# A change to a kernel

A Trainium2 kernel in Tile for eight cores. Each change is traced through the code before it is run; then its result is given, and at the end why.

## The inputs

From the reference program:

~~~python
D_MODEL = 1024
BATCH = 1
SEQ = 512
DEPTH = 1
N_MEM = 256
D_MIX = D_MODEL
POOL_WIDTH = D_MIX // 2
POOL_WINDOWS = (2, 4, 8, 16)
POOL_GROUPS = len(POOL_WINDOWS)
POOL_GROUP_DIM = POOL_WIDTH // POOL_GROUPS
SGU_WIDTH = D_MIX - POOL_WIDTH
SGU_HEADS = 4
SGU_HEAD_DIM = SGU_WIDTH // SGU_HEADS
CHUNK = 128
D_IN_PROJ = POOL_WIDTH + 2 * SGU_WIDTH
XATTN_HEADS = 4
XATTN_HEAD_DIM = D_MODEL // XATTN_HEADS
D_FF = 2816
CONV_WIDTH = 3
EPS = 1e-6
ATTN_HEADS = 8
HEAD_DIM = 64
ATTN_WIDTH = ATTN_HEADS * HEAD_DIM
CONV_WIDTH_2 = D_MODEL - ATTN_WIDTH
CONV_KERNEL = 31
FFN_KERNEL = 3
BLOCK_Q = 128
IN_WIDTH = 3 * ATTN_WIDTH + 2 * CONV_WIDTH_2
_drawn_inputs = setup_float32
def setup_float32(seed=0):
    out = dict(first_inputs(seed))
    for name, value in second_inputs(seed + 1).items():
        if name != "x":
            out[name + "_2"] = value
    return out
def setup_float32(seed=0):
    import zlib
    import numpy as np
    out = dict(_drawn_inputs(seed))
    spreads = {}
    factors = {'sgu_g': 3.735,
     'sgu_b': 2.856,
     'norm_xattn_g': 8.0,
     'mem_norm_g': 7.955,
     'conv_b': 4.377,
     'norm1_g_2': 5.606,
     'q_norm_g_2': 8.0,
     'k_norm_g_2': 8.0,
     'conv_dw_b_2': 8.0,
     'conv_ln_g_2': 24.484,
     'conv_ln_b_2': 47.431,
     'norm2_g_2': 5.4,
     'ffn_dw_b_2': 31.167,
     'norm_ffn_g': 3.893}
    for name, (base, spread) in spreads.items():
        noise = np.random.default_rng([zlib.crc32(name.encode()), seed]).standard_normal(out[name].shape)
        drawn = base * np.exp(spread * noise) if base else spread * noise
        out[name] = __import__('jax').numpy.asarray(drawn.astype(out[name].dtype))
    for name, factor in factors.items():
        out[name] = (out[name] * factor).astype(out[name].dtype)
    return out
def setup_inputs():
    return {k: jnp.asarray(v).astype(jnp.bfloat16) for k, v in setup_float32(0).items()}
~~~

## The kernel

This version passes the check below. Parts that the changes do not touch are left out, as marked.

~~~python
import numpy as np
import ml_dtypes
import concourse.bass as bass
from concourse import mybir
BF = mybir.dt.bfloat16
F16 = mybir.dt.float16
F32 = mybir.dt.float32
I32 = mybir.dt.int32
A = mybir.ActivationFunctionType
O = mybir.AluOpType
AX = mybir.AxisListType
G = [list(range(8))]
EPS = 1e-6
C8 = ("core_a", "core_b", "hbm")
def input_shard_spec():
    return {
        "wk": (None, None, C8),
# ... lines 18 to 21 left out
def _tables():
    core = np.zeros((8, 257), np.float32)
    for c in range(8):
        core[c, 0] = 0.0 if c == 0 else 1.0
        t = np.arange(64) + 64 * c
        for g, w in enumerate((2, 4, 8, 16)):
            core[c, 1 + 64 * g:65 + 64 * g] = 1.0 / np.minimum(t + 1, w)
# ... lines 29 to 46 stand in the diff
        tc.psum_pool(name="ps", bufs=8) as pp,
    ):
        r_kv = [sb.tile([128, 8, 256], F16, name=f"r_kv{i}") for i in range(3)]
        r_x3 = sb.tile([128, 8, 64], F16, name="r_x3")
        r_h = [sb.tile([128, 2048], F16, name=f"r_h{i}") for i in range(2)]
        r_rs = sb.tile([128, 8, 64], F16, name="r_rs")
# ... lines 53 to 57 left out
        with tc.collective(replica_groups=G, shared_outs=[t[64:128] if t is r_cv else t[:] for t in allr], sems=30) as cc:
            sems = list(cc.sems)
            def gather(dst, src, pat=None):
# ... lines 61 to 64 left out
                inc = cc.remote_dma_broadcast_einops(dst, src, remote_sem=sem, repeat=pat)
                cc.wait_inc(sem, inc, acquire=[dst])
            def alltoall(dst, src):
                n = len(src.shape)
                f = " ".join("abcd"[: n - 2])
                sem = sems.pop()
# ... lines 71 to 77 stand in the diff
        self._tc, self._eng = tc, eng
    def __getattr__(self, name):
        f = getattr(self._eng, name)
        if not callable(f):
            return f
        def call(*a, **k):
            i = f(*a, **k)
            if i is not None and hasattr(i, "ins"):
# ... lines 86 to 92 stand in the diff
    def psum(shape, dt=F32):
        return pp.tile(shape, dt, name="bank", tag="bank")
    def mm(o, l, r, s, e, pin=False, **k):
        i = PE.matmul(o, lhsT=l, rhs=r, start=s, stop=e, **k)
    def pin(i):
        return i
    p1cm = tc.sbuf_pool(name="p1", bufs=1)
    p1 = p1cm.__enter__()
    pid = nc.sync.partition_id()
    par = pid % 2
    x = ins["x"][0]
    rows = lambda ap, f=128: ap.rearrange("(k f) -> k f", f=f)
    w_in = [sb.tile([128, 8, 512], BF, name=f"w_in{i}") for i in range(3)]
    w_v, w_p, w_u = w_in
    def load_in(eng, i, k0, k1):
        c = (1024, 0, 512)[i]
        eng.dma_start(out=w_in[i][:, k0:k1, :],
                      in_=ins["w_in"][0, 128 * k0:128 * k1, c:c + 512].rearrange("(k p) f -> p k f", p=128))
    load_in(S, 1, 0, 2)
    onesb = sb.tile([128, 128], BF, name="onesb")
    V.memset(onesb[:], 1.0)
    wz = sb.tile([128, 512], BF, name="wz")
    V.memset(wz[:], 0.0)
    onesf = sb.tile([128, 128], F32, name="onesf")
# ... lines 117 to 124 stand in the diff
    S.activation(t_gelu[:], onesf[:, 0:1], A.Gelu, scale=0.0)
    load_in(S, 0, 0, 4)
    load_in(S, 0, 4, 8)
    xa = p1.tile([128, 1024], BF, name="xa")
    xh = p1.tile([16, 1024], BF, name="xh")
    Q.dma_start(out=xa[0:64, :], in_=x[bass.ds(pid * 64, 64), :])
    Q.dma_start(out=xa[64:128, :], in_=x[bass.ds((pid // 2) * 128 + (1 - par) * 64, 64), :])
    Q.dma_start(out=xh[:], in_=x[bass.ds(((pid + 7) % 8) * 64 + 48, 16), :])
    load_in(Q, 1, 4, 8)
    load_in(Q, 2, 0, 4)
    load_in(Q, 2, 4, 8)
# ... lines 136 to 142 stand in the diff
    corer = p1.tile([1, 257], F32, name="corer")
    P.dma_start(out=corer[:], in_=d_core[bass.ds(ppid, 1), :])
    swt = p1.tile([64, 4, 128], BF, name="swt")
    sw = ins["sgu_w"][0]
    P.dma_start(out=swt[:, :, 0:64], in_=sw[:, bass.ds(ppar * 64, 64), bass.ds(ppar * 64, 64)].rearrange("h t s -> t h s"))
    P.dma_start(out=swt[:, :, 64:128], in_=sw[:, bass.ds(ppar * 64, 64), bass.ds((1 - ppar) * 64, 64)].rearrange("h t s -> t h s"))
    mskt = p1.tile([64, 128], BF, name="mskt")
    P.dma_start(out=mskt[:], in_=d_mask[bass.ds(ppar, 1), :, :].rearrange("o t s -> (o t) s"))
    sgb = p1.tile([128, 4, 64], BF, name="sgb")
    sgbr = p1.tile([1, 4, 64], BF, name="sgbr")
    P.dma_start(out=sgbr[:], in_=ins["sgu_b"][0:1, :, bass.ds(ppar * 64, 64)])
    pw = p1.tile([128, 4, 128], BF, name="pw")
    P.dma_start(out=pw[:], in_=ins["pool_w"][0].rearrange("g c d -> c g d"))
    va1 = sb.tile([34, 128], BF, name="va1")
    V.memset(va1[:], 0.0)
    vb = sb.tile([33, 128], BF, name="vb")
    V.memset(vb[:], 0.0)
    cvt = cv = sb.tile([4, 3, 384], BF, name="cv")
# ... lines 161 to 167 stand in the diff
        (va1[33:34, 0:64], ins["k_norm_g_2"][0:1, :]),
        (cv[0:3, 0:2, 0:352], ins["conv_w"][0].rearrange("k (g f) -> k g f", g=2)[:, :, c352]),
# ... lines 170 to 181 stand in the diff
            o, i = small.pop(0)
            Q.dma_start(out=o, in_=i)
    memt = p1.tile([128, 2, 1024], BF, name="memt")
    Q.dma_start(out=memt[:], in_=ins["mem"][0].rearrange("(b p) f -> p b f", p=128))
    g_mem = p1.tile([128, 8], BF, name="g_mem")
    Q.dma_start(out=g_mem[:], in_=ins["mem_norm_g"][0].rearrange("(p k) -> p k", p=128))
    g_mem = g_mem[:]
    w_k = p1.tile([128, 8, 128], BF, name="w_k")
# ... lines 190 to 203 stand in the diff
    some(len(small))
    def load_up(up, i):
        src = lambda g: ins[up][0, :, bass.ds(pid * 352 + g * 2816, 352)].rearrange("(k p) f -> p k f", p=128)
        if i == 0:
            wt_ = sb.tile([128, 2, 8, 352], BF, name="wu0", tag="w_out")
            wl_ = wt_[:, 1]
            Q.dma_start(out=wt_[:, 0], in_=src(0))
            def late(h, ap):
                V.tensor_copy(wl_[0:1, 4 * h, 0:1], ap)
                Q.dma_start(out=wl_[:, 4 * h:4 * h + 4], in_=src(1)[:, 4 * h:4 * h + 4])
# ... lines 214 to 217 left out
        for g in range(2):
            Q.dma_start(out=wu[g][:], in_=src(g))
        return [t[:] for t in wu]
    def load_dn(dn, i):
        wd = sb.tile([128, 3, 1024], BF, name=f"wd{i}", tag=["w_in2", "wd1"][i])
        V.tensor_copy(wd[0:1, 0:3, 0:1], (r_m if i else r_rs)[0:1, 0, 0:3].unsqueeze(2))
        Q.dma_start(out=wd[:, 0:2, :], in_=ins[dn][0, 0:256, :].rearrange("(k p) f -> p k f", p=128))
        Q.dma_start(out=wd[0:96, 2, :], in_=ins[dn][0, 256:352, :])
        return wd
    def after_ag(ap, src=None):
        if src is not None:
            V.tensor_copy(ap, src.broadcast_to(list(ap.shape)) if len(ap.shape) == 2 else src.unsqueeze(2).broadcast_to(list(ap.shape)))
            return
        V.tensor_copy(ap, r_rs[0:1, 0, 0:ap.shape[1]].unsqueeze(2) if len(ap.shape) == 3 else r_rs[0:1, 0, 0:1])
    identh = sb.tile([128, 128], F16, name="identh")
    identf = sb.tile([128, 128], F32, name="identf")
    V.tensor_copy(identh[:], identb)
# ... lines 235 to 241 stand in the diff
    onesh = sb.tile([128, 128], F16, name="onesh")
    V.memset(onesh[:], 1.0)
    def mm_(o, l, r, s, e):
        return PE.matmul(o, lhsT=l, rhs=r, start=s, stop=e)
    def warm(n):
        t = psum([128, 512])
        for i in range(n):
            (mm_(t[:], onesb[:], wz[:], True, True))
# ... lines 250 to 254 left out
    def powr(dst, m):
        P.tensor_tensor(dst, m, mhalf[0:m.shape[0], 0:m.shape[1]], op=O.pow)
    def inv_row(dst, col, scale, rows=slice(0, 128), hot=0):
        m, r = (wk.tile([64, 1], F32, name=f"ir_{c}") for c in "mr")
        d = wk.tile([64, 64], F32, name="ir_d")
        V.tensor_scalar(out=m[:], in0=col, scalar1=scale, scalar2=EPS, op0=O.mult, op1=O.add)
        powr(r[:], m[:])
        V.tensor_scalar(out=d[:], in0=identf[0:64, 0:64], scalar1=r[:, 0:1], scalar2=None, op0=O.mult)
        def spread():
            warm(hot)
            pb = psum([128, 64])
            mm(pb[rows, :], onesf[0:64, rows], d[:], True, True)
            V.tensor_copy(dst, pb[rows, :])
        return spread
    def bc(ap, n):
        return ap.unsqueeze(2).broadcast_to([ap.shape[0], ap.shape[1], n])
    def bcm(ap, k):
        return ap.unsqueeze(1).broadcast_to([ap.shape[0], k, ap.shape[1]])
    def pair(pool, name, n=64, dt=F32, tag=None):
        return [pool.tile([128, 4, n], dt, name=f"{name}{i}", tag=f"{tag or name}{i}") for i in range(2)]
    def table(func, after):
        t = wk.tile([128, 1], F32, name="tbl")
        S.activation(t[0:after.shape[0]], after[:, 0:1], func, scale=0.0)
# ... lines 278 to 283 left out
    warm(8)
    pva = psum([128, 8], BF)
    PE.transpose(pva[:], va[:], identb[0:8, 0:8])
    warm(3)
    pxa = [psum([128, 4, 128], BF) for _ in range(2)]
    for k in range(8):
        PE.transpose(pxa[k // 4][:, k % 4, :], xa[:, 128 * k:128 * k + 128], identb)
    pxh = psum([128, 8, 16], BF)
    for k in range(8):
        PE.transpose(pxh[:, k, :], xh[:, 128 * k:128 * k + 128], identb[0:16, 0:16])
    pcr = psum([128, 257])
    mm(pcr[:], onesf[0:1, :], corer[:], True, True)
    warm(2)
    V.tensor_copy(ga[:, 0:8], pva[:])
    x32 = pair(p1, "x32", 80)
    x80 = pair(p1, "x80", 80)
    xgh = pair(p1, "xgh", 144, F16)
    xgl = pair(p1, "xgl", 80, F16)
    xT = [t[:, :, 16:80] for t in x80]
    for i in range(2):
        V.tensor_tensor(xgh[i][:, :, 16:144], pxa[i][:], bc(g_mix[:, hsl(i)], 128), op=O.mult)
        V.tensor_tensor(xgh[i][:, :, 0:16], pxh[:, hsl(i)], bc(g_mix[:, hsl(i)], 16), op=O.mult)
    S.activation(junk[:], xa[:], A.Square, accum_out=ssa[:, 0:1])
    for i in range(2):
        S.copy(xT[i], pxa[i][:, :, 0:64])
        S.copy(x80[i][:, :, 0:16], pxh[:, hsl(i)])
    S.activation(junk[0:16, :], xh[:], A.Square, accum_out=ssa[0:16, 1:2])
    V.tensor_copy(core[:], pcr[:])
    P.tensor_tensor(x32[0][:], x80[0][:], bc(g_mix[:, hsl(0)], 80), op=O.mult)
    P.tensor_tensor(xgl[0][:], x32[0][:], xgh[0][:, :, 0:80], op=O.subtract)
    V.tensor_tensor(x32[1][:], x80[1][:], bc(g_mix[:, hsl(1)], 80), op=O.mult)
    mrs = sb.tile([128, 2], F32, name="mrs")
    V.tensor_scalar(out=mrs[:], in0=ssa[:], scalar1=1.0 / 1024, scalar2=EPS, op0=O.mult, op1=O.add)
    powr(rsa[:], mrs[:])
    V.tensor_tensor(xgl[1][:], x32[1][:], xgh[1][:, :, 0:80], op=O.subtract)
    V.tensor_scalar(out=rsa[0:16, 1:2], in0=rsa[0:16, 1:2], scalar1=core[0:16, 0:1], scalar2=None, op0=O.mult)
    dg = p1.tile([128, 80], F32, name="dg")
    V.tensor_scalar(out=dg[0:64, 16:80], in0=identf[0:64, 0:64], scalar1=rsa[0:64, 0:1], scalar2=None, op0=O.mult)
    V.tensor_scalar(out=dg[0:16, 0:16], in0=identf[0:16, 0:16], scalar1=rsa[0:16, 1:2], scalar2=None, op0=O.mult)
# ... lines 323 to 325 left out
    def feat(ps, w, ts, kh, c0, first, last):
        for m in range(4):
            for i, t in enumerate(ts):
                for k in range(4):
                    mm(ps[:, m, :], w[:, 4 * kh + k, 128 * m:128 * m + 128], t[kh][:, k, c0:80],
                       first and m == 0 and i == 0 and k == 0, last and i == len(ts) - 1 and k == 3, skip_group_check=True)
    def tokv(kh):
        for k in range(4):
            mm(pv[:], xgh[kh][:, k, 16:144], w_v[:, 4 * kh + k, :], kh == 0 and k == 0, kh == 1 and k == 3)
# ... lines 335 to 340 left out
    mm(prb[:, 16:80], onesf[0:64, :], dg[0:64, 16:80], True, True)
    mm(prb[:, 0:16], onesf[0:16, :], dg[0:16, 0:16], True, True)
# ... lines 343 to 347 left out
    V.tensor_tensor(p32[:], ppp[:], bcm(rb[:], 4), op=O.mult)
    V.tensor_tensor(swt[:], swt[:], bcm(mskt[:], 4), op=O.mult)
    feat(pu, w_u, (xgh, xgl), 1, 16, False, True)
    psw = psum([128, 4, 64], BF)
    for h in range(4):
        PE.transpose(psw[:, h, :], swt[:, h, :], identb[0:64, 0:64])
    swT = p1.tile([128, 4, 64], BF, name="swT")
    psg = psum([128, 4, 64])
    mm(psg[:], onesb[0:1, :], sgbr[:], True, True)
    pvx = psum([128, 16], BF)
    PE.transpose(pvx[:], vx[:], identb[0:16, 0:16])
    vg = p1.tile([128, 512], F32, name="vg")
    S.activation(vg[:], pv[:], A.Gelu, scale=rsa[:, 0:1])
# ... lines 361 to 366 left out
    V.tensor_scalar(out=rvm[:], in0=mv[:, 1:2], scalar1=1.0, scalar2=EPS, op0=O.mult, op1=O.add)
# ... lines 368 to 370 left out
    P.tensor_tensor(s2[:, :, 1:80], p32[:, :, 1:80], p32[:, :, 0:79], op=O.add)
    P.tensor_tensor(s4[:, 1:4, 3:80], s2[:, 1:4, 3:80], s2[:, 1:4, 1:78], op=O.add)
    P.tensor_tensor(s8[:, 2:4, 7:80], s4[:, 2:4, 7:80], s4[:, 2:4, 3:76], op=O.add)
    d32 = p1.tile([128, 4, 64], F32, name="d32")
    inv = core[:, 1:257].rearrange("p (g t) -> p g t", g=4)
    powr(rv[:], rvm[:])
    P.tensor_tensor(d32[:, 3, :], s8[:, 3, 16:80], s8[:, 3, 8:72], op=O.add)
    for g, t in enumerate((s2, s4, s8, None)):
        P.tensor_tensor(d32[:, g, :], d32[:, 3, :] if t is None else t[:, g, 16:80], inv[:, g, :], op=O.mult)
    P.tensor_tensor(d32[:], d32[:], p32[:, :, 16:80], op=O.subtract)
    nmv = sb.tile([128, 1], F32, name="nmv")
    V.scalar_tensor_tensor(out=nmv[:], in0=mv[:, 0:1], scalar=-1.0, in1=rv[:], op0=O.mult, op1=O.mult)
    vh = p1.tile([128, 512], F16, name="vh")
    vl = p1.tile([128, 512], F16, name="vl")
    S.activation(vh[:], vg[:], A.Identity, scale=rv[:, 0:1], bias=nmv[:, 0:1])
    vn = p1.tile([128, 512], F32, name="vn")
    V.tensor_scalar(out=vn[:], in0=vg[:], scalar1=rv[:, 0:1], scalar2=nmv[:, 0:1], op0=O.mult, op1=O.add)
    V.tensor_copy(swT[:], psw[:])
    V.tensor_tensor(vl[:], vn[:], vh[:], op=O.subtract)
    u32 = p1.tile([128, 4, 64], F32, name="u32")
    V.tensor_tensor(u32[:], pu[:], bcm(rb[:, 16:80], 4), op=O.mult)
    S.activation(u32[:], u32[:], A.Gelu)
# ... lines 393 to 396 left out
    V.tensor_tensor(ug[:], u32[:], bc(sgu_g, 64), op=O.mult)
    V.tensor_tensor(ub[:], u32[:], sgb[:], op=O.mult)
    pz = psum([128, 4, 64])
    for h in range(4):
        mm(pz[:, h, :], vh[:, 128 * h:128 * h + 128], swT[:, h, :], True, False)
        mm(pz[:, h, :], vl[:, 128 * h:128 * h + 128], swT[:, h, :], False, True)
    ssm = sb.tile([128, 2], F32, name="ssm")
    rsm = sb.tile([128, 2], F32, name="rsm")
    memT = pair(p1, "memT", 256, BF)
    pms = []
    for i in range(2):
        pm = psum([128, 4, 256], BF)
        for k in range(4):
# ... lines 410 to 415 stand in the diff
    dh = p1.tile([128, 4, 64], F16, name="dh")
    dl = p1.tile([128, 4, 64], F16, name="dl")
    S.copy(dh[:], d32[:])
    V.tensor_tensor(dl[:], d32[:], dh[:], op=O.subtract)
    V.tensor_tensor(y32[1][:], pz[:], ug[:], op=O.mult)
    V.tensor_tensor(y32[1][:], y32[1][:], ub[:], op=O.add)
    S.activation(junk[:], memt[:, 0, :], A.Square, accum_out=ssm[:, 0:1])
    S.copy(yh[1][:], y32[1][:])
    pyp = psum([128, 4, 64])
    for g in range(4):
        mm(pyp[:, g, :], pw[:, g, :], dh[:, g, :], True, False)
        mm(pyp[:, g, :], pw[:, g, :], dl[:, g, :], False, True)
    V.tensor_tensor(y32[0][:], pyp[:], bc(pscale, 64), op=O.mult)
# ... lines 429 to 434 stand in the diff
    wkh = p1.tile([128, 8, 128], F16, name="wkh")
# ... lines 436 to 441 stand in the diff
    def resid(ps, hi_, lo_, banks=(0, 1)):
        for i in banks:
            mm(ps[i][:], identh[:], hi_[i][:], True, False, skip_group_check=True)
            mm(ps[i][:], identh[:], lo_[i][:], False, False, skip_group_check=True)
    def wsel(w, k):
        return w[k // 4][:, k % 4, :] if isinstance(w, list) else w[:, k, :]
    def proj_half(ps, w, kh, acts, ms=range(8), first=True, ks=range(4)):
        for m in ms:
            for ai, act in enumerate(acts):
                for k in ks:
                    mm(ps[m // 4][:, m % 4, :], wsel(w, 4 * kh + k)[:, 128 * m:128 * m + 128], act[kh][:, k, :],
                       first and kh == 0 and m % 4 == 0 and ai == 0 and k == 0, kh == 1 and ai == len(acts) - 1 and k == 3,
                       skip_group_check=True)
    def proj_late(ps, w, acts):
        for ks in ((0, 1), (2, 3)):
            proj_half(ps, w, 1, acts, ks=ks)
    mrm = sb.tile([128, 2], F32, name="mrm")
# ... lines 459 to 464 stand in the diff
    proj_half(ph, w_out, 0, (yh, yl))
    proj_late(ph, w_out, (yh, yl))
    dgm = p1.tile([128, 2, 128], F32, name="dgm")
    prm = psum([128, 2, 128])
    for b in range(2):
        V.tensor_scalar(out=dgm[:, b], in0=identf[:], scalar1=rsm[:, b:b + 1], scalar2=None, op0=O.mult)
    pk = psum([128, 256])
    for t in (wkh, wkl):
        for i in range(8):
            mm(pk[:], t[:, i, :], memT[i // 4][:, i % 4, :], t is wkh and i == 0, t is wkl and i == 7, skip_group_check=True)
    for b in range(2):
        mm(prm[:, b], onesf[:], dgm[:, b], True, True)
    h1 = pair(p1, "h1")
    t32 = pair(p1, "t32")
    ah = pair(p1, "ah", 64, F16)
    al = pair(p1, "al", 64, F16)
    sq = pair(p1, "sq", 64, BF)
    for i in range(2):
        V.tensor_tensor(h1[i][:], ph[i][:], xT[i], op=O.add)
        V.tensor_tensor(t32[i][:], h1[i][:], bc(g_xa[:, hsl(i)], 64), op=O.mult)
        S.copy(ah[i][:], t32[i][:])
    for i in range(2):
        V.tensor_tensor(al[i][:], t32[i][:], ah[i][:], op=O.subtract)
    rmb = p1.tile([128, 256], F32, name="rmb")
    V.tensor_copy(rmb[:], prm[:].rearrange("p b t -> p (b t)"))
    V.tensor_tensor(s_kv[0][:], pk[:], rmb[:], op=O.mult)
    gather(r_kv[0][:], s_kv[0][:])
    h1h = pair(p1, "h1h", 64, F16)
    h1l = pair(p1, "h1l", 64, F16)
    for i in range(2):
        S.activation(sq[i][:], h1[i][:], A.Square)
    for i in range(2):
# ... lines 497 to 562 stand in the diff
    rse = [sb.tile([128, 1], F32, name=f"rse{i}") for i in range(2)]
    e16 = [p1.tile([128, 256], F16, name=f"e16{i}") for i in range(2)]
    prT = [p1.tile([128, 2, 128], F16, name=f"prT{i}") for i in range(2)]
    oh = pair(p1, "oh", 64, F16)
    pscs = [psum([128, 256]) for _ in range(2)]
    for hp in range(2):
        n = 0
        for qa, ko in ((qh, 0), (ql, 0)):
            for d in range(2):
                for hh in range(2):
                    kt = 2 * (2 * hp + hh) + d
                    mm(pscs[hp][64 * hh:64 * hh + 64, :], qa[hp][:, kt % 4, :], r_kv[ko][:, kt, :], n == 0, n == 3)
                n += 1
    pva1 = psum([128, 34], BF)
    PE.transpose(pva1[:], va1[:], identb[0:34, 0:34])
# ... lines 578 to 588 stand in the diff
        for b in range(2):
            PE.transpose(ppt[:, b, :], e16[hp][:, 128 * b:128 * b + 128], identh[:])
        (V.tensor_copy if hp == 0 else S.copy)(prT[hp][:], ppt[:])
        resid(pw_, h1h, h1l, (hp,))
    for hp in range(2):
        po = psum([128, 4, 64])
        for hh in range(2):
            for d in range(2):
                kt = 2 * hh + d
                for b in range(2):
                    mm(po[:, kt, :], r_kv[2][:, 4 * hp + kt, 128 * b:128 * b + 128],
                       prT[hp][:, b, 64 * hh:64 * hh + 64], b == 0, b == 1)
# ... lines 601 to 606 stand in the diff
    gqk = gqk[:, 0:1]
    proj_half(pw_, w_o, 0, (oh,), first=False)
    proj_late(pw_, w_o, (oh,))
    W = (128, 128, 96)
    def send_act(i, pool, ps, g):
        qs, s = pair(pool, f"sc{i}", 64, BF), pair(pool, f"s_h{i}", 64, F16)
        V.tensor_tensor(s[0][:], ps[0][:], bc(g[:, hsl(0)], 64), op=O.mult)
        gather(rh2[0], s[0][:], "R p k t -> S p k R t")
        for hf in range(2):
            S.activation(qs[hf][:], ps[hf][:], A.Square)
        V.tensor_tensor(s[1][:], ps[1][:], bc(g[:, hsl(1)], 64), op=O.mult)
        gather(rh2[1], s[1][:], "R p k t -> S p k R t")
# ... lines 619 to 624 left out
    def send_rs(i, qs, hot):
        warm(hot)
        ps = psum([64, 1])
        for hf in range(2):
            for k in range(4):
                mm(ps[:], qs[hf][:, k, :], onesb[:, 0:1], hf == 0 and k == 0, hf == 1 and k == 3)
        s_rs = p2.tile([128, 64], F16, name=f"s_rs{i}")
        inv_row(s_rs[:], ps[:], 1.0 / 1024, hot=3)()
        gather(r_rs[:], s_rs[:])
        return s_rs
    hs = [p2.tile([128, 514], F16, name=f"hs{i}") for i in range(4)]
    for t in hs:
        P.memset(t[:, 0:2], 0.0)
    def ffn(i, wu, wd, first, done):
        rr = r_rs
        rbc = rr[:].rearrange("p r t -> p (r t)")
        def conv(h_, t, w, j, g):
            c = gc[0:w, 3 * g + j]
            V.tensor_scalar(out=t[0:w], in0=h_[0:w, 2:514], scalar1=c[:, 2:3], scalar2=c[:, 3:4], op0=O.mult, op1=O.add)
            yield
            for k in (1, 0):
                V.scalar_tensor_tensor(out=t[0:w], in0=h_[0:w, k:k + 512], scalar=c[:, k:k + 1], in1=t[0:w],
                                       op0=O.mult, op1=O.add)
                yield
        def conv_ap(h_, t, w, j, g):
            c = gc[0:w, 3 * g + j]
            pin(S.activation(t[0:w], h_[0:w, 2:514], A.Identity, scale=c[:, 2:3], bias=c[:, 3:4]))
            for k in (1, 0):
                u = wk.tile([128, 512], F16, name=f"cu{k}")
                pin(S.activation(u[0:w], h_[0:w, k:k + 512], A.Copy, scale=c[:, k:k + 1]))
                P.tensor_tensor(t[0:w], t[0:w], u[0:w], op=O.add)
        act, late = [], []
        pus = [[psum([128, 512]) for _ in range(2)] for _ in range(2)]
        def up1(j, g, kh):
            for k in range(4):
                mm(pus[j][g][0:W[j], :], wu[g][:, 4 * kh + k, 128 * j:128 * j + W[j]], rh2[kh][:, k],
# ... lines 661 to 664 left out
        for j in range(3):
# ... lines 666 to 679 left out
            if j == 2:
                c = gc[0:w, j]
                S.activation(tg[0:w], hg_[0:w, 2:514], A.Identity, scale=c[:, 2:3], bias=c[:, 3:4])
                u = [wk.tile([128, 512], F16, name=f"cu{k}") for k in range(2)]
                for k in (1, 0):
                    S.activation(u[k][0:w], hg_[0:w, k:k + 512], A.Copy, scale=c[:, k:k + 1])
# ... lines 686 to 690 left out
                for k in (1, 0):
                    V.tensor_tensor(tg[0:w], tg[0:w], u[k][0:w], op=O.add)
                S.activation(tg[0:w], tg[0:w], A.Silu)
                next(steps)
            else:
                list(conv(hg_, tg, w, j, 0))
                S.activation(tg[0:w], tg[0:w], A.Silu)
# ... lines 698 to 707 left out
        def down(m, j):
            w = W[j]
            mm(pd[m][:], wd[0:w, j, 128 * m:128 * m + 128], act[j][0:w], j == 0, j == 2, pin=True)
# ... lines 711 to 714 left out
        for m in range(8):
            for j in range(2 if m < n else 0, 3):
                down(m, j)
            if m % 2:
                pin(V.tensor_copy(sd[m // 2][:, :, 1, :], pd[m][:]))
                alltoall(r_dn[m // 2][:], sd[m // 2][:])
            else:
                pin(S.copy(sd[m // 2][:, :, 0, :], pd[m][:]))
        for pc_ in range(4):
# ... lines 724 to 729 stand in the diff
        S.copy(h2h[i][:], pw_[i][:])
        V.tensor_tensor(h2l[i][:], pw_[i][:], h2h[i][:], op=O.subtract)
    wd1 = load_dn("w_down", 0)
    w_i2 = sb.tile([128, 8, 5, 64], BF, name="w_i2")
    after_ag(w_i2[0:1, 0, 0, 0:1])
    for g in range(5):
        Q.dma_start(out=w_i2[:, :, g, :], in_=ins["w_in_2"][0, :, bass.ds(pid * 64 + g * 512, 64)].rearrange("(k p) f -> p k f", p=128))
# ... lines 737 to 739 left out
    Q.dma_start(out=w_o2[0:64], in_=ins["w_out_2"][0, 0:512, :].rearrange("(k p) f -> p k f", p=64))
    Q.dma_start(out=w_o2[64:128], in_=ins["w_out_2"][0, 512:1024, :].rearrange("(k p) f -> p k f", p=64))
# ... lines 742 to 747 left out
    h3 = pair(p2, "h3")
    hg = pair(p2, "hg")
    x2 = pair(p2, "x2")
    q2 = pair(p2, "q2", 64, BF)
    def reduce1(pc_, rd):
        if pc_ == 0:
            resid(res, h2h, h2l)
        for r in range(8):
            mm(res[pc_ // 2][:, 2 * (pc_ % 2):2 * (pc_ % 2) + 2, :], identh[:], rd[:, r], False, r == 7, skip_group_check=True)
        warm(1)
        if pc_ % 2:
            i = pc_ // 2
            s = p2.tile([128, 4, 64], F16, name=f"s_h1{i}")
            V.tensor_tensor(s[:], res[i][:], bc(gg[:, hsl(i)], 64), op=O.mult)
            gather(rh2[i], s[:], "R p k t -> S p k R t")
            S.activation(q2[i][:], res[i][:], A.Square)
            S.copy(h3[i][:], res[i][:])
    ffn(0, wu1, wd1, True, reduce1)
    pcl = psum([128, 2])
    def sums(i):
        for d in range(2):
            for k in range(4):
                mm(pcl[64 * d:64 * d + 64, :], q2[i][:, k, :], g1s[:, 4 * i + k, :], i == 0 and k == 0, i == 1 and k == 3,
                   skip_group_check=True)
    def in2(ps, kh, g0, n, bs=range(4)):
        for b in bs:
            for k in range(4):
                mm(ps[b // 2][:, b % 2], r_h[kh][:, 512 * k + 128 * b:512 * k + 128 * b + 128],
# ... lines 776 to 780 left out
    warm(2)
# ... lines 782 to 791 left out
    V.tensor_scalar(out=am[:], in0=pcl[:, 0:1], scalar1=1.0 / 1024, scalar2=EPS, op0=O.mult, op1=O.add)
    V.tensor_copy(mf[:], am[0:64])
    V.scalar_tensor_tensor(out=am[:], in0=am[:], scalar=EPS * 1024, in1=pcl[:, 1:2], op0=O.mult, op1=O.add)
    s_m = p2.tile([128, 8], F32, name="s_m")
    V.memset(s_m[:, 2:8], 0.0)
    V.tensor_scalar(out=s_m[:, 1:2], in0=am[:], scalar1=1.0 / 1024, scalar2=None, op0=O.mult)
    powr(s_m[:, 0:1], s_m[:, 1:2])
    gather(r_m[:], s_m[:])
    powr(rfc[:], mf[:])
    dgf = p2.tile([64, 64], F32, name="dgf")
    P.tensor_scalar(out=dgf[:], in0=identf[0:64, 0:64], scalar1=rfc[:, 0:1], scalar2=None, op0=O.mult)
# ... lines 803 to 808 left out
    V.tensor_scalar(out=rhalf[:], in0=rcol[:, 0, :], scalar1=0.5, scalar2=None, op0=O.mult)
    for i in range(2):
        P.tensor_tensor(hg[i][:], h3[i][:], bc(g_fin[:, hsl(i)], 64), op=O.mult)
    sqk = [p2.tile([128, 4, 64], F32, name=f"sqk{i}") for i in range(2)]
    ssq = p2.tile([128, 8], F32, name="ssq")
    for i in range(2):
        pin(S.activation(sqk[i][:], tok(pqk[i]), A.Square, scale=0.125))
    rqk = [p2.tile([128, 4], F32, name=f"rqk{i}") for i in range(2)]
    qkn = [p2.tile([128, 4, 64], F16, name=f"qkn{i}") for i in range(2)]
    for i in range(2):
        V.tensor_reduce(ssq[:, 4 * i:4 * i + 4], sqk[i][:], axis=AX.X, op=O.add)
        m = p2.tile([128, 2, 2], F32, name=f"ssm{i}")
        V.scalar_tensor_tensor(out=m[:], in0=bc(rcol[:, 1, 2 * i:2 * i + 2], 2), scalar=EPS,
                               in1=ssq[:, 4 * i:4 * i + 4].rearrange("p (b t) -> p b t", t=2), op0=O.mult, op1=O.add)
        powr(rqk[i][:], m[:].rearrange("p b t -> p (b t)"))
# ... lines 824 to 827 left out
    for i in range(2):
        for b in range(2):
            S.activation(th[i][:, b], pvab[i][:, b, 2, :], A.Tanh, scale=rhalf[:, 2 * i + b:2 * i + b + 1])
        V.tensor_tensor(qkn[i][:], tok(pqk[i]), bc(rqk[i][:], 64), op=O.mult)
        V.scalar_tensor_tensor(out=th[i][:], in0=th[i][:], scalar=1.0, in1=pvab[i][:, :, 1, :], op0=O.add, op1=O.mult)
        V.tensor_tensor(cg[i][:], th[i][:], bc(rhalf[:, 2 * i:2 * i + 2], 64), op=O.mult)
    warm(2)
    for i in range(2):
        for b in range(2 * i, 2 * i + 2):
            for t in range(2):
                PE.transpose(pqt[t][:, b, :], qkn[i][:, 2 * (b % 2) + t, :], identh[:])
        for b in range(2 * i, 2 * i + 2):
            for d in range(2):
                PE.transpose(pct[64 * d:64 * d + 64, b, :], cg[i][:, b % 2, :], identh[:])
        if i == 0:
            pf = psum([128, 64])
            mm(pf[:], onesf[0:64, :], dgf[:], True, True)
    rf = p2.tile([128, 64], F32, name="rf")
    warm(2)
    cpad = p2.tile([128, 544], F16, name="cpad")
    P.memset(cpad[:, 0:30], 0.0)
    P.memset(cpad[:, 540:544], 0.0)
    table(A.Softplus, th[1][:, 0])
    qT = p2.tile([64, 512], F16, name="qT")
    kT = p2.tile([64, 512], F16, name="kT")
    S.copy(kT[:], pqt[1][:].rearrange("p b t -> p (b t)"))
    V.tensor_scalar(out=qT[:], in0=pqt[0][:].rearrange("p b t -> p (b t)"), scalar1=gqk, scalar2=0.125,
                    op0=O.mult, op1=O.mult)
# ... lines 856 to 858 left out
    def conv31(j0, j1):
        for j in range(j0, j1):
            for d in range(2):
                mm(pcv[d][64 * d:64 * d + 64, :], dgd[:, j, :], cpad[:, 256 * d + 2 * j:256 * d + 2 * j + 256], j == 0, j == 15)
    vt = p2.tile([128, 4, 64], F16, name="vt")
    for i in range(2):
        V.tensor_tensor(vt[:, 2 * i:2 * i + 2], pvab[i][:, :, 0, :], bc(rcol[:, 0, 2 * i:2 * i + 2], 64), op=O.mult)
    pzs, sps, sls = [], [], []
    for j in range(4):
        n = 512 - 128 * j
        ps = psum([128, 512])
        mm(ps[:, 0:n], kT[:, 128 * j:128 * j + 128], qT[:, 128 * j:512], True, False, pin=True, skip_group_check=True)
# ... lines 871 to 873 left out
    for j in range(4):
# ... lines 875 to 877 left out
        S.activation(sf[:, 0:n], pzs[j][:, 0:n], A.Softplus)
        P.affine_select(out=sp[:, 0:128], in_=sf[:, 0:128], pattern=[[1, 128]], base=0, channel_multiplier=-1,
                        compare_op=O.is_gt, fill=0.0)
# ... lines 881 to 886 left out
    table(A.Exp, sf[:])
    def conv_out(d):
        hd = slice(64 * d, 64 * d + 64)
        src = pcv[d][hd].rearrange("p (s t) -> p s t", s=4)
        if d == 0:
            S.activation(s_cv[hi, hsl(d)], src, A.Identity, bias=gb[hd, 16:17])
        else:
            V.tensor_scalar(out=s_cv[hi, hsl(d)], in0=src, scalar1=gb[hd, 16:17], scalar2=None, op0=O.add)
    conv_out(0)
    for j in range(4):
        n = 512 - 128 * j
        sl = p2.tile([128, 512], F16, name=f"sl{j}")
        V.tensor_tensor(sl[:, 0:n], sfs[j][:, 0:n], sps[j][:, 0:n], op=O.subtract)
# ... lines 900 to 903 left out
    alltoall(r_cv[hi], s_cv[hi])
    for i in range(2):
        P.tensor_tensor(x2[i][:], hg[i][:], bcm(rf[:], 4), op=O.mult)
    pat = psum([128, 512])
    wts = []
    for j in range(4):
        n = 512 - 128 * j
        mm(pzs[j][:, 0:n], ntri[:], sps[j][:, 0:n], False, False, pin=True, skip_group_check=True)
        mm(pzs[j][:, 0:n], nident[:], sls[j][:, 0:n], False, j == 3, pin=True, skip_group_check=True)
        for j2 in range(j + 1, 4):
            n2 = 512 - 128 * j2
            mm(pzs[j][:, 128 * (j2 - j):n], nones[:], sps[j2][:, 0:n2], False, j2 == 3, pin=True, skip_group_check=True)
        wt = p2.tile([128, 512], F16, name=f"wt{j}")
        pin(V.tensor_scalar(out=pzs[j][:, 0:128], in0=pzs[j][:, 0:128], scalar1=0.0, scalar2=None, op0=O.min))
        pin(S.activation(wt[:, 0:n], pzs[j][:, 0:n], A.Exp))
        P.affine_select(out=wt[:, 0:128], in_=wt[:, 0:128], pattern=[[1, 128]], base=0, channel_multiplier=-1,
                        compare_op=O.is_gt, fill=0.0)
        wts.append(wt)
    table(A.Silu, wts[3][:])
    x2h = pair(p2, "x2h", 64, F16)
    x2l = pair(p2, "x2l", 64, F16)
    for i in range(2):
        S.copy(x2h[i][:], x2[i][:])
    def attend(js):
        for j in js:
            mm(pat[0:64, 128 * j:512], vt[:, j, :], wts[j][:, 0:512 - 128 * j], j == 0, j == 3, skip_group_check=True)
    pmn = psum([128, 64])
    for r in range(8):
        mm(pmn[hi, :], onesh[hi, 0:64], r_cv[hi, r, :], r == 0, r == 7, pin=True)
    mean = p2.tile([128, 64], F16, name="mean")
    pin(V.tensor_scalar(out=mean[hi], in0=pmn[hi], scalar1=1.0 / 512, scalar2=None, op0=O.mult))
    xc = p2.tile([128, 8, 64], F16, name="xc")
    V.tensor_tensor(xc[hi], r_cv[hi], bcm(mean[hi], 8), op=O.subtract)
    xq = p2.tile([128, 8, 64], BF, name="xq")
    V.tensor_tensor(xq[hi], xc[hi], xc[hi], op=O.mult)
    attend((0, 1))
    pvr = psum([64, 1])
    for r in range(8):
        mm(pvr[:], xq[hi, r, :], onesb[hi, 0:1], r == 0, r == 7, pin=True)
    attend((2, 3))
    V.tensor_tensor(xc[hi], xc[hi], lnt[hi, 0], op=O.mult)
    rl16 = p2.tile([128, 64], F16, name="rl16")
    spread = inv_row(rl16[hi], pvr[:], 1.0 / 512, rows=hi, hot=1)
    for i in range(2):
        P.tensor_tensor(x2l[i][:], x2[i][:], x2h[i][:], op=O.subtract)
    s_at = p2.tile([64, 8, 64], F16, name="s_at")
    pin(S.copy(s_at[:], pat[0:64].rearrange("p (s t) -> p s t", s=8)))
    alltoall(r_at[0:64], s_at[:])
    spread()
    yc = pair(p2, "yc", 64, F16)
    cat = pair(p2, "cat", 64, F16)
    for i in range(2):
        P.tensor_copy(cat[i][0:64], r_at[:, hsl(i)])
    for i in range(2):
        V.tensor_tensor(yc[i][hi], xc[hi, hsl(i)], bcm(rl16[hi], 4), op=O.mult)
        V.tensor_tensor(yc[i][hi], yc[i][hi], lnt[hi, 1, hsl(i)], op=O.add)
        S.activation(cat[i][hi], yc[i][hi], A.Silu)
    px = [psum([128, 4, 64]) for _ in range(2)]
    resid(px, x2h, x2l)
    warm(2)
# ... lines 964 to 968 left out
    for i in range(2):
        S.copy(x3t[:, hsl(i)], px[i][:])
    alltoall(r_x3[:], x3t[:])
# ... lines 972 to 975 left out
    def up(t0, n, j, between=None):
        w, c = W[j], gc[0:W[j], 6 + j]
# ... lines 978 to 981 left out
        for i, (kh, g) in enumerate(order):
            for k in range(4):
                mm(pu_[g][0:w, :], wu2[g][:, 4 * kh + k, 128 * j:128 * j + w], r_h[kh][:, 512 * k + t0:512 * k + t0 + n],
                   kh == 0 and k == 0, kh == 1 and k == 3, skip_group_check=True)
            if i == 1 and between:
                after = between()
# ... lines 988 to 996 left out
        def steps_act():
            gate()
            S.activation(t_, h_(2), A.Identity, scale=c[:, 2:3], bias=c[:, 3:4])
            u = [wk.tile([128, n], F16, name=f"cu{k}") for k in range(2)]
            for k in (1, 0):
                S.activation(u[k][0:w], h_(k), A.Copy, scale=c[:, k:k + 1])
            if between:
                after()
            val()
            yield
            for k in (1, 0):
                V.tensor_tensor(t_, t_, u[k][0:w], op=O.add)
            S.activation(t_, t_, A.Silu)
            yield
            (P if j == 0 else V).tensor_tensor(a_[0:w], t_, v_, op=O.mult)
            yield
        def steps_dve():
            gate()
            yield
            V.tensor_scalar(out=t_, in0=h_(2), scalar1=c[:, 2:3], scalar2=c[:, 3:4], op0=O.mult, op1=O.add)
            yield
            V.scalar_tensor_tensor(out=t_, in0=h_(1), scalar=c[:, 1:2], in1=t_, op0=O.mult, op1=O.add)
            yield
            V.scalar_tensor_tensor(out=t_, in0=h_(0), scalar=c[:, 0:1], in1=t_, op0=O.mult, op1=O.add)
# ... lines 1021 to 1041 left out
    def finish(a0, n, rd, ro, eng):
# ... lines 1043 to 1048 left out
        def after():
# ... lines 1050 to 1081 left out
~~~

## The check

Each version is built for the chip and then run in the instruction-level simulator with its race detector on. The run must end, and the outputs must be finite and agree with the reference within bounds. A version can fail by a data race, a semaphore race, a deadlock, NaN or inf, wrong values, a read of memory that it has not written, or a refusal by the build. The simulator fills memory that was never written with NaN and refuses most reads of bytes that still belong to an earlier tile. Tile gives a tile its slot at its first write; tiles of one tag take their slots in the order in which the code first writes them, while other ready work may be reordered; a deadlock over slots is found when the kernel is built.

## Change 1, to the kernel above

~~~diff
--- before.py
+++ after.py
@@ -29,18 +29,15 @@
     m = np.zeros((2, 64, 128), np.float32)
     m[:, :, :64] = np.tril(np.ones((64, 64)))[None]
     m[1, :, 64:] = 1.0
-    ident = np.eye(128, dtype=np.float32)
-    negtri = -np.tril(np.ones((128, 128), np.float32))
     b = lambda v: v.astype(ml_dtypes.bfloat16)
-    return core, b(m), b(np.concatenate([ident, negtri], 1))
+    return core, b(m)
 def kernel(tc, ins, outs):
     nc = tc.nc
     out = outs[0]
     PE, V, S, P, Q = nc.tensor, nc.vector, nc.scalar, nc.gpsimd, nc.sync
-    t_core, t_mask, t_sq = _tables()
+    t_core, t_mask = _tables()
     d_core = nc.inline_tensor(t_core)
     d_mask = nc.inline_tensor(t_mask)
-    d_sq = nc.inline_tensor(t_sq)
     with (
         tc.sbuf_pool(name="sb", bufs=1) as sb,
         tc.sbuf_pool(name="wk", bufs=2) as wk,
@@ -71,7 +68,7 @@
                 inc = cc.remote_dma_broadcast_einops(
                     dst, src, remote_sem=sem, rearrange=f"R p S {f} -> S p R {f}")
                 cc.wait_inc(sem, inc, acquire=[dst])
-            _body(tc, nc, ins, out, sb, wk, pp, gather, alltoall, d_core, d_mask, d_sq,
+            _body(tc, nc, ins, out, sb, wk, pp, gather, alltoall, d_core, d_mask,
                   r_kv, r_x3, r_h, r_rs, r_dn, r_at, r_cv, r_m)
 class _InOrder:
     def __init__(self, tc, eng):
@@ -86,7 +83,7 @@
                 self._tc.keep_in_program_order(i)
             return i
         return call
-def _body(tc, nc, ins, out, sb, wk, pp, gather, alltoall, d_core, d_mask, d_sq,
+def _body(tc, nc, ins, out, sb, wk, pp, gather, alltoall, d_core, d_mask,
           r_kv, r_x3, r_h, r_rs, r_dn, r_at, r_cv, r_m):
     rh2 = [t[:].rearrange("p (k r t) -> p k r t", r=8, k=4) for t in r_h]
     PE, V, S, P, Q = (_InOrder(tc, e) for e in (nc.tensor, nc.vector, nc.scalar, nc.gpsimd, nc.sync))
@@ -117,8 +114,10 @@
     V.memset(onesf[:], 1.0)
     va = sb.tile([8, 128], BF, name="va")
     vx = sb.tile([16, 128], BF, name="vx")
-    sqt = sb.tile([128, 256], BF, name="sqt")
-    S.dma_start(out=sqt[:], in_=d_sq[:, :])
+    identt = sb.tile([128, 128], BF, name="identt")
+    identb = identt[:]
+    P.affine_select(out=identb, in_=onesb[:], pattern=[[1, 128]], base=0, channel_multiplier=-1,
+                    compare_op=O.is_equal, fill=0.0)
     S.dma_start(out=va[:], in_=rows(ins["norm_mix_g"][0]))
     load_in(S, 1, 2, 4)
     t_gelu = sb.tile([128, 1], F32, name="t_gelu")
@@ -136,7 +135,6 @@
     Q.dma_start(out=vx[0:8, :], in_=rows(ins["norm_xattn_g"][0]))
     Q.dma_start(out=vx[8:12, :], in_=rows(ins["sgu_g"][0]))
     Q.dma_start(out=vx[12:16, :], in_=rows(ins["pool_scale"][0]))
-    identb = sqt[:, 0:128]
     ppid = nc.gpsimd.partition_id()
     ppar = ppid % 2
     core = p1.tile([128, 257], F32, name="core")
@@ -161,7 +159,15 @@
     V.memset(cv[:, :, 352:384], 0.0)
     cw = ins["conv_dw_w_2"][0]
     c64, c352 = bass.ds(pid * 64, 64), bass.ds(pid * 352, 352)
-    small = [(va1[8 * i:8 * i + 8, :], rows(ins[n][:] if n == "final_norm_g" else ins[n][0]))
+    small = [
+        (vb[0:16, 0:64], cw[0:31:2, c64]),
+        (vb[0:15, 64:128], cw[1:31:2, c64]),
+        (vb[16:17, 0:64], ins["conv_dw_b_2"][0:1, c64]),
+        (vb[16:17, 64:128], ins["conv_dw_b_2"][0:1, c64]),
+        (vb[17:25, 64:128], rows(ins["conv_ln_g_2"][0], 64)),
+        (vb[25:33, 64:128], rows(ins["conv_ln_b_2"][0], 64)),
+    ]
+    small += [(va1[8 * i:8 * i + 8, :], rows(ins[n][:] if n == "final_norm_g" else ins[n][0]))
              for i, n in enumerate(["norm_ffn_g", "final_norm_g", "norm1_g_2", "norm2_g_2"])]
     small += [
         (va1[32:33, 0:64], ins["q_norm_g_2"][0:1, :]),
@@ -170,12 +176,6 @@
         (cv[3:4, 0:2, 0:352], ins["conv_b"].rearrange("k (g f) -> k g f", g=2)[:, :, c352]),
         (cv[0:3, 2, 0:352], ins["ffn_dw_w_2"][0, :, c352]),
         (cv[3:4, 2, 0:352], ins["ffn_dw_b_2"][0:1, c352]),
-        (vb[0:16, 0:64], cw[0:31:2, c64]),
-        (vb[0:15, 64:128], cw[1:31:2, c64]),
-        (vb[16:17, 0:64], ins["conv_dw_b_2"][0:1, c64]),
-        (vb[16:17, 64:128], ins["conv_dw_b_2"][0:1, c64]),
-        (vb[17:25, 64:128], rows(ins["conv_ln_g_2"][0], 64)),
-        (vb[25:33, 64:128], rows(ins["conv_ln_b_2"][0], 64)),
     ]
     def some(n):
         for _ in range(n):
@@ -190,14 +190,14 @@
     Q.dma_start(out=w_k[:], in_=ins["wk"][0].rearrange("(p k) f -> p k f", p=128))
     w_v2 = p1.tile([128, 8, 128], BF, name="w_v2")
     Q.dma_start(out=w_v2[:], in_=ins["wv"][0].rearrange("(p k) f -> p k f", p=128))
-    some(2)
+    some(6)
     def big(n, tag=None):
         w = sb.tile([128, 8, 1024], BF, name=n, tag=tag or n)
         for i in range(4):
             Q.dma_start(out=w[:, 2 * i:2 * i + 2, :],
                         in_=ins[n][0, 256 * i:256 * i + 256, :].rearrange("(k p) f -> p k f", p=128))
             if i % 2:
-                some(3)
+                some(2)
         return w
     w_out = big("w_out")
     w_q = big("wq")
@@ -235,7 +235,6 @@
     V.tensor_copy(identf[:], identb)
     ntri = sb.tile([128, 128], F16, name="ntri")
     nones = sb.tile([128, 128], F16, name="nones")
-    V.tensor_copy(ntri[:], sqt[:, 128:256])
     V.memset(nones[:], -1.0)
     nident = sb.tile([128, 128], F16, name="nident")
     V.tensor_scalar(out=nident[:], in0=identb, scalar1=-1.0, scalar2=None, op0=O.mult)
@@ -410,6 +409,17 @@
             for b in range(2):
                 PE.transpose(pm[:, k, 128 * b:128 * b + 128], memt[:, b, 4 * i + k::8], identb)
         pms.append(pm)
+    pvb = psum([128, 34], BF)
+    PE.transpose(pvb[:, 0:33], vb[:], identb[0:33, 0:33])
+    gb = sb.tile([128, 33], F32, name="gb")
+    lnh = gb[:, 17:33]
+    lnt = sb.tile([128, 2, 8, 64], F16, name="lnt")
+    id2 = sb.tile([128, 64], BF, name="id2")
+    P.tensor_tensor(id2[:], identt[:, 0:64], identt[:, 64:128], op=O.add)
+    dgd = sb.tile([128, 16, 64], BF, name="dgd")
+    def dgd_step(j0, j1):
+        for j in range(j0, j1):
+            P.tensor_scalar(out=dgd[:, j, :], in0=id2[:], scalar1=gb[:, j:j + 1], scalar2=None, op0=O.mult)
     y32 = pair(p1, "y32")
     yh = pair(p1, "yh", 64, F16)
     yl = pair(p1, "yl", 64, F16)
@@ -429,6 +439,7 @@
     S.copy(yh[0][:], y32[0][:])
     V.tensor_tensor(yl[1][:], y32[1][:], yh[1][:], op=O.subtract)
     V.tensor_tensor(yl[0][:], y32[0][:], yh[0][:], op=O.subtract)
+    V.tensor_copy(gb[:], pvb[:, 0:33])
     V.tensor_copy(memT[1][:], pms[1][:])
     S.copy(memT[0][:], pms[0][:])
     wk32 = p1.tile([128, 8, 128], F32, name="wk32")
@@ -436,6 +447,7 @@
     wkl = p1.tile([128, 8, 128], F16, name="wkl")
     wvg = p1.tile([128, 8, 128], F16, name="wvg")
     P.tensor_tensor(wk32[:], w_k[:], bc(g_mem, 128), op=O.mult)
+    dgd_step(0, 3)
     V.tensor_tensor(wvg[:], w_v2[:], bc(g_mem, 128), op=O.mult)
     S.activation(junk[:], memt[:, 1, :], A.Square, accum_out=ssm[:, 1:2])
     S.copy(wkh[:], wk32[:])
@@ -459,6 +471,7 @@
     V.tensor_scalar(out=mrm[:], in0=ssm[:], scalar1=1.0 / 1024, scalar2=EPS, op0=O.mult, op1=O.add)
     powr(rsm[:], mrm[:])
     P.tensor_tensor(wkl[:], wk32[:], wkh[:], op=O.subtract)
+    dgd_step(3, 8)
     s_kv = [p1.tile([128, 256], F16, name=f"s_kv{i}") for i in range(2)]
     warm(3)
     ph = [psum([128, 4, 64]) for _ in range(2)]
@@ -497,66 +510,48 @@
         S.copy(h1h[i][:], h1[i][:])
     table(A.Exp, u32[:, 0])
     w_o = []
-    def load_wo(i, k, after):
+    def load_wo(i, k, n, after):
         if k == 0:
             w_o.append(sb.tile([128, 4, 1024], BF, name=f"wo{i}", tag=f"w_in{i}"))
         w = w_o[i]
         V.tensor_copy(w[0:1, k, 0:1], after[0:1, 0:1])
-        Q.dma_start(out=w[:, k:k + 2], in_=ins["wo"][0, 512 * i + 128 * k:512 * i + 128 * k + 256, :].rearrange("(k p) f -> p k f", p=128))
-    load_wo(0, 0, s_kv[0])
-    load_wo(0, 2, s_kv[0])
-    load_wo(1, 0, s_kv[0])
+        Q.dma_start(out=w[:, k:k + n], in_=ins["wo"][0, 512 * i + 128 * k:512 * i + 128 * (k + n), :].rearrange("(k p) f -> p k f", p=128))
+    load_wo(0, 0, 2, s_kv[0])
+    load_wo(0, 2, 2, s_kv[0])
+    load_wo(1, 0, 1, s_kv[0])
     pq = [psum([128, 4, 64]) for _ in range(2)]
     proj_half(pq, w_q, 0, (ah, al), range(4))
-    pss = psum([64, 1])
+    pss = psum([128, 1])
     for i in range(2):
         for k in range(4):
-            mm(pss[:], sq[i][:, k, :], onesb[:, 0:1], i == 0 and k == 0, i == 1 and k == 3)
-    rq = p1.tile([128, 64], F32, name="rq")
-    spread = inv_row(rq[:], pss[:], 1.0 / 1024)
+            mm(pss[:], bcm(sq[i][:, k, :], 2), onesb[:, 0:1], i == 0 and k == 0, i == 1 and k == 3)
+    rq, mq = (p1.tile([128, 1], F32, name=n) for n in ("rq", "mq"))
+    V.tensor_scalar(out=mq[:], in0=pss[:], scalar1=256.0 / 1024, scalar2=256 * EPS, op0=O.mult, op1=O.add)
+    powr(rq[:], mq[:])
+    dgd_step(8, 16)
+    for i in range(2):
+        P.tensor_copy(lnt[:, i], bc(lnh[:, 8 * i:8 * i + 8], 64))
     for i in range(2):
         V.tensor_tensor(h1l[i][:], h1[i][:], h1h[i][:], op=O.subtract)
     proj_half(pq, w_q, 0, (ah, al), range(4, 8))
-    spread()
     proj_half(pq, w_q, 1, (ah, al), ks=(0, 1))
-    pvb = psum([128, 34], BF)
-    PE.transpose(pvb[:, 0:33], vb[:], identb[0:33, 0:33])
-    gb = sb.tile([128, 33], F32, name="gb")
-    V.tensor_copy(gb[:], pvb[:, 0:33])
-    pcvt = psum([128, 9, 4], BF)
-    for g in range(3):
-        for j in range(3):
-            PE.transpose(pcvt[:, 3 * g + j, :], cvt[:, g, 128 * j:128 * j + 128], identb[0:4, 0:4])
-    gc = sb.tile([128, 9, 4], F32, name="gc")
-    V.tensor_copy(gc[:], pcvt[:])
-    lnh = sb.tile([128, 16], F32, name="lnh")
-    V.tensor_copy(lnh[:], gb[:, 17:33])
-    lnt = sb.tile([128, 2, 8, 64], F16, name="lnt")
-    id2 = sb.tile([128, 64], BF, name="id2")
-    V.tensor_tensor(id2[:], sqt[:, 0:64], sqt[:, 64:128], op=O.add)
-    dgd = sb.tile([128, 16, 64], BF, name="dgd")
-    for j in range(16):
-        P.tensor_scalar(out=dgd[:, j, :], in0=id2[:], scalar1=gb[:, j:j + 1], scalar2=None, op0=O.mult)
-    for i in range(2):
-        P.tensor_copy(lnt[:, i], bc(lnh[:, 8 * i:8 * i + 8], 64))
     proj_half(pq, w_q, 1, (ah, al), ks=(2, 3))
     pvv = psum([128, 2, 128])
     for b in range(2):
         for k in range(8):
             mm(pvv[:, b], memT[k // 4][:, k % 4, 128 * b:128 * b + 128], wvg[:, k, :], b == 0 and k == 0, k == 7, skip_group_check=True)
-    for b in range(2):
-        S.activation(s_kv[1][:, 128 * b:128 * b + 128], pvv[:, b], A.Copy, scale=rsm[:, b:b + 1])
-    q32 = pair(p1, "q32")
     qh = pair(p1, "qh", 64, F16)
     ql = pair(p1, "ql", 64, F16)
     def qsplit(i):
-        for t in (qh, q32):
-            V.scalar_tensor_tensor(out=t[i][:], in0=pq[i][:], scalar=1.0 / 16, in1=bcm(rq[:], 4), op0=O.mult, op1=O.mult)
-        V.tensor_tensor(ql[i][:], q32[i][:], qh[i][:], op=O.subtract)
+        S.copy(qh[i][:], pq[i][:])
+        V.tensor_tensor(ql[i][:], pq[i][:], qh[i][:], op=O.subtract)
     qsplit(0)
+    qsplit(1)
+    for b in range(2):
+        S.activation(s_kv[1][:, 128 * b:128 * b + 128], pvv[:, b], A.Copy, scale=rsm[:, b:b + 1])
     gather(r_kv[2][:], s_kv[1][:])
-    qsplit(1)
-    load_wo(1, 2, s_kv[1])
+    for k in range(1, 4):
+        load_wo(1, k, 1, s_kv[1])
     wu1, wu1_late = load_up("w_up", 0)
     nmx = [sb.tile([128, 1], F32, name=f"nmx{i}") for i in range(2)]
     sme = [sb.tile([128, 1], F32, name=f"sme{i}") for i in range(2)]
@@ -578,11 +573,17 @@
     ga1 = sb.tile([128, 34], F32, name="ga1")
     for hp in range(2):
         V.tensor_reduce(nmx[hp][:], pscs[hp][:], axis=AX.X, op=O.max, negate=True)
-        S.activation(e16[hp][:], pscs[hp][:], A.Exp, bias=nmx[hp][:], accum_out=sme[hp][:])
+        V.tensor_tensor(nmx[hp][:], nmx[hp][:], rq[:], op=O.mult)
+        S.activation(e16[hp][:], pscs[hp][:], A.Exp, bias=nmx[hp][:], scale=rq[:, 0:1], accum_out=sme[hp][:])
     for hp in range(2):
         V.reciprocal(rse[hp][:], sme[hp][:])
         V.tensor_scalar(out=e16[hp][:], in0=e16[hp][:], scalar1=rse[hp][:], scalar2=None, op0=O.mult)
-    warm(2)
+    pcvt = psum([128, 9, 4], BF)
+    for g in range(3):
+        for j in range(3):
+            PE.transpose(pcvt[:, 3 * g + j, :], cvt[:, g, 128 * j:128 * j + 128], identb[0:4, 0:4])
+    gc = sb.tile([128, 9, 4], F32, name="gc")
+    warm(1)
     pw_ = [psum([128, 4, 64]) for _ in range(2)]
     for hp in range(2):
         ppt = psum([128, 2, 128], F16)
@@ -601,6 +602,7 @@
         (S.copy if hp == 0 else V.tensor_copy)(oh[hp][:], po[:])
     table(A.Silu, oh[0][:, 0])
     V.tensor_copy(ga1[:], pva1[:])
+    V.tensor_copy(gc[:], pcvt[:])
     g_ffn, g_fin, g_n1, g_n2 = (ga1[:, 8 * i:8 * i + 8] for i in range(4))
     gqk = sb.tile([64, 1], F32, name="gqk")
     V.tensor_tensor(gqk[:], ga1[0:64, 32:33], ga1[0:64, 33:34], op=O.mult)
@@ -724,6 +726,8 @@
             done(pc_, r_dn[pc_])
     s_rs = send_rs(0, sq_ag, 3)
     wu1_late(1, s_rs[0:1, 0:1])
+    P.affine_select(out=ntri[:], in_=nones[:], pattern=[[-1, 128]], base=0, channel_multiplier=1,
+                    compare_op=O.is_ge, fill=0.0)
     h2h = pair(p2, "h2h", 64, F16)
     h2l = pair(p2, "h2l", 64, F16)
     for i in range(2):
~~~

### Trace

1. Hunks in order.
- `_tables`, `kernel`, `_body`: the `d_sq` inline tensor is dropped from definition and signature.
- `sqt` [128,256] becomes `identt` [128,128] BF, written by `P.affine_select`.
- `small` is reordered with the six `vb` entries first. The `some` counts become 6, then 2 per odd `i`.
- The early `ntri` copy is removed. A late `P.affine_select` builds it from `nones`.
- `pvb`, `gb`, `id2`, `dgd` and `lnt` move up to just after the `pms` loop. `lnh` becomes a view of `gb`, and `dgd` is filled by three `dgd_step` calls.
- `load_wo` takes `n`. `pss` becomes [128,1], `rq` becomes a [128,1] column, and `q32` and the spread disappear.
- `qsplit` stores raw q. Softmax gets `scale=rq`.
- `pcvt`/`gc` move to after the softmax, and `warm(2)` becomes `warm(1)`.

2. Identity. With `pattern=[[1, 128]]` and `channel_multiplier=-1` the tested value is f − p. The kernel uses the same form with `is_gt` to keep f > p. `is_equal` keeps the one where f = p and fills 0 elsewhere: row 0 keeps column 0, row 64 column 64, row 127 column 127. The source `onesb` is memset by V above it. Operands are SBUF, so GpSimd may touch them. Every printed `identb` read (`identh`, `identf`, `nident`, the transposes) follows.

3. `ntri`. With `pattern=[[-1, 128]]`, `channel_multiplier=1` and `is_ge`, the value is p − f, and −1 is kept where f ≤ p. That is −tril with the diagonal, the removed `negtri`. `nones` is filled by `V.memset(nones[:], -1.0)` much earlier. The printed readers of `ntri` are in `mm(pzs[j][:, 0:n], ntri[:], ...)`, after `ffn(0, ...)` and hence after the new write. The tile has its own name in `sb`.

4. `small`. Entries: 6 `vb`, 4 `va1` rows, 2 norm rows, 4 `cv`, 16 in all. Issues: 6, then 2 at i=1 and i=3 of each of two `big` calls, which is 8, giving 14. `some(len(small))` takes the last 2. All six `vb` loads are issued by `some(6)`, after `V.memset(vb[:], 0.0)`. Row 15, columns 64:128, has no load and stays zero, a written value.

5. `gb` and `dgd`. The order is `PE.transpose(pvb[:, 0:33], vb[:], ...)`, then `V.tensor_copy(gb[:], pvb[:, 0:33])` after `yl[0]`, then `dgd_step(0, 3)`, (3, 8), (8, 16): j = 0..2, 3..7, 8..15, all sixteen once. `id2` reads halves of `identt` on the same partitions. Can P, kept in order, block on `gb` while V waits for P? The V copy needs only `pvb` plus V's earlier `yl` work, none of which waits for a P instruction issued after `dgd_step(0, 3)`. `wk32`, which S's `wkh` needs, precedes it on P. There is no cycle. `lnt[:, i]` is [128,8,64] and reads `gb[:, 17+8i : 25+8i]`, as before.

6. PSUM slots around the early `pvb`. Live at `pyp`: `pz`, two `pms`, `pvb`, then `pyp`, five of eight. Each `pm` is 4·256·2 = 2048 bytes, one bank. Printed evacuations of earlier banks (`p32`, `swT`, `u32`, `vg`) stand before those of `pz`. A few evacuations are in left-out lines. `gb` is evacuated before `memT`, so `pvb` is gone when `pk` and `pq` need banks. The 33-column BF transpose also writes the half-word of column 33; `pvb` has 34 columns.

7. Late `pcvt`. Tiles first written: `pscs` ×2, `pva1`, `pcvt`, warm, then `ppt`, `pw_[0]`, `ppt`, `pw_[1]`, then two `po`. `pva1` and `pcvt` are held until V's copies after the `oh` copies, and `oh[1]` needs the second `po`. Does this starve? `pscs` is freed by the Exp and warm by PE itself. Held are `pva1`, `pcvt` and two `pw_`, so four. Two `ppt` and two `po` make eight even without reuse, so the free pool suffices. A strict rotation would put the second `po` on `pva1`'s slot, but allocation is from a free pool. `gc` is copied before its first printed use in `ffn`.

8. `pss`. `bcm(sq[i][:, k, :], 2)` is [128,2,64] with step 0, so the stationary operand has 128 columns, column m being token m % 64. Dim 0 is still the partition, and the repeat is an element step, which the Trainium skill's SBUF page allows for later dims. Output is [128,1] in one bank, one group: start at i=0,k=0, stop at i=1,k=3. Rows 0..63 and 64..127 hold the same sums. 3-D operands already serve as moving operands; for the stationary side no printed line refuses one.

9. Scale algebra. `mq` = 256·(ss/1024 + EPS), so `rq` = rstd/16, the old `1.0 / 16` times rstd. Score rows are 64·hh + t, so partition p needs token p % 64, which step 8 provides. `nmx` = −max(raw), then times `rq`; `rq` > 0, so Exp receives rq·(s − max) ≤ 0. `scale` and `bias` are fp32 [128,1] SBUF columns, a form `vh` already uses. The in-place `nmx` product precedes the Exp in code and Tile orders it.

10. `qsplit`. `S.copy(qh)` rounds raw q to fp16 and `ql` = pq − qh holds the remainder; V has one PSUM input. Raw q lacks rstd/16, but `ah` is already an unnormalised fp16 value and the projection is about unit gain, far below 65504. The hi/lo pair keeps its relative accuracy.

11. `load_wo`. Slab 0: k=0,2 with n=2. Slab 1: k=0, then 1, 2, 3 with n=1. Source rows 512i+128k to +128n cover 0..1023 once, and every slice has its gate write then its DMA. The tile is 4·1024·2 = 8192 bytes, equal to `w_in1`. `s_kv[1]` is written by S before both the gather and the gates. p1 loses `q32` and the wide `rq`; `sb` loses half of `sqt` and `lnh`, so space shrinks.

12. Weighing. No read precedes its writer and no bank cycle appears. The riskiest new access is the step-0 stationary operand of `pss`; `pss = psum([128, 1])` matches its 128 columns, and the rows agree with `pscs`. A smaller risk is bank pressure from `pcvt`, closed by the count of eight. The forecast is that the version passes.

Verdict before the run: it passes the check (chance of passing: 85 in 100).

### Result

The version was refused by the build.

~~~text
AssertionError: matmul: the stationary operand (lhsT) lowers to [[256, 128], [0, 2], [1, 64]], which must be a [K, M] pattern with exactly one free dimension (got 3 dims including the partition dim); slice or rearrange lhsT so its free dims merge (the compiler back end: "RHS AP can only have one free dimension")
~~~

## Trying a fix

The message refuses a stationary operand of pattern [[256, 128], [0, 2], [1, 64]]: it has two free dimensions where a matmul takes one. That is bcm(sq[i][:, k, :], 2) in the pss matmul. Each sq tile holds 4·64 = 256 elements per partition, hence [256, 128]; bcm adds [0, 2] before the 64 tokens. A step of 0 cannot merge with [1, 64] into one run of 128. Change 1 introduced this operand to double the sums. A repair must still fill partitions 0..63 and 64..127 of rq, because rq scales score rows 64·hh + t. Two matmuls with the plain 64-column operand, one per output half, supply this without another tile, as sums does for pcl. No other printed lhsT uses bcm or bc.

~~~diff
--- before.py
+++ after.py
@@ -525,5 +525,7 @@
     for i in range(2):
         for k in range(4):
-            mm(pss[:], bcm(sq[i][:, k, :], 2), onesb[:, 0:1], i == 0 and k == 0, i == 1 and k == 3)
+            for d in range(2):
+                mm(pss[64 * d:64 * d + 64, :], sq[i][:, k, :], onesb[:, 0:1], i == 0 and k == 0, i == 1 and k == 3,
+                   skip_group_check=True)
     rq, mq = (p1.tile([128, 1], F32, name=n) for n in ("rq", "mq"))
     V.tensor_scalar(out=mq[:], in0=pss[:], scalar1=256.0 / 1024, scalar2=256 * EPS, op0=O.mult, op1=O.add)
~~~

Each lhsT is now [128, 64] with one free dimension. The halves occupy separate PSUM quadrants, so the start flag of the second does not clear the bits of the first, and each adds eight products. All 128 rows are written before mq reads them. The patch adds eight small matmuls and no bank. What remains is a fault hidden behind the early refusal: a slot deadlock around the moved pvb or pcvt, or an error bound. The printed order shows neither. Chance of passing: 87 in 100.

The patched version passed the check.

The run confirms that a stationary operand with one free dimension, used once per output half, removes the refusal, and that no second fault hid behind it in the check; the patched version was not run on a chip. The patch cures the fault for the check. It keeps the [128, 1] `pss` and the column `rq`, and gives up the single matmul per `i` and `k`: sixteen now stand in place of eight.

## Why change 1 failed

The rule that decides comes from the message: `lhsT` must be a [K, M] pattern with exactly one free dimension. Merging the repeat with the 64 columns would need an outer step of 64. Before the change the operand was the plain slice `sq[i][:, k, :]`, `pss` was [64, 1], and `inv_row` spread the result over 128 partitions with a matmul of its own, so no repeat reached `lhsT`.

On a chip. The build refuses this version, so no program exists and nothing reaches a chip.

The trace in hindsight. Step 8 reached the right line and formed the shape [128,2,64], then let it go on two grounds. The first was the rule on element steps in later dims, which is about how an operand is addressed; that a step is addressed correctly does not make the pattern acceptable to every operand of a matmul. The second was "no printed line refuses one", which closes a step on the absence of a rule.

The printed code gave a warning. Other stationary operands in view have one free dimension: `memT[...][:, k % 4, 128 * b:...]`, `r_h[kh][:, 512 * k + 128 * b:...]`, `vh[:, 128 * h:128 * h + 128]`. The 3-D operands that step 8 leaned on without naming them, such as `sgbr[:]`, `hi_[i][:]` in `resid` and `rh2[kh][:, k]`, stand on the moving side. These three are also contiguous, so their free dims merge into one, which the step-0 repeat cannot do.

The code also held the form that the patched version uses: `sums` fills the two halves of `pcl` with one matmul each, from the plain slice `q2[i][:, k, :]`.

Step 12 named this operand the riskiest access, but closed it with a column count, which says nothing of the pattern's form.

To carry over. When a change puts a broadcast or rearranged view into `lhsT` of a matmul, write out its [step, count] list and check that the free dims merge into one; a step-0 repeat in front of the columns does not, even where the same view is accepted by other operands.
